# A change to a kernel

A Trainium2 kernel in raw Bass. Each change is traced through the code before it is run; then its result is given, and at the end why.

## The inputs

From the reference program:

~~~python
D_MODEL = 1024
BATCH = 1
SEQ = 256
DEPTH = 1
HEAD_DIM = 64
N_HEADS_MOBA = 8
N_HEADS_SB = 8
D_MOBA = N_HEADS_MOBA * HEAD_DIM
D_SB = N_HEADS_SB * HEAD_DIM
MOBA_BLOCK = 256
MOBA_TOP_K = 3
Q_CHUNK = 128
ROPE_THETA = 500000.0
ROPE_DIM = HEAD_DIM // 4
D_FF = 2816
FFN_RES = 0.5
EPS = 1e-6
D_IN = 3 * D_MOBA + 3 * D_SB + 2 * D_MODEL
NEG = -1e30
N_HEADS_FOX = 8
N_HEADS_DSA = 8
N_IDX_HEADS = 8
IDX_DIM = 64
TOPK_MAX = 256
Q_BLOCK = 128
N_BUCKETS = 32
MAX_DISTANCE = 128
NEG_INF = -1e30
FOX_W = N_HEADS_FOX * HEAD_DIM
DSA_W = N_HEADS_DSA * HEAD_DIM
IDX_Q_W = N_IDX_HEADS * IDX_DIM
IN_SPLITS = (FOX_W, FOX_W, FOX_W, N_HEADS_FOX,
             DSA_W, HEAD_DIM, HEAD_DIM,
             IDX_Q_W, IDX_DIM, N_IDX_HEADS,
             D_MODEL, D_MODEL)
IN_WIDTH = 3 * FOX_W + N_HEADS_FOX + DSA_W + 2 * HEAD_DIM + IDX_Q_W + IDX_DIM + N_IDX_HEADS + 2 * D_MODEL
_drawn_inputs = setup_inputs
def setup_inputs(seed=0):
    out = dict(first_inputs(seed))
    for name, value in second_inputs(seed + 1).items():
        if name != "x":
            out[name + "_2"] = value
    return out
def setup_inputs(seed=0):
    import zlib
    import numpy as np
    out = dict(_drawn_inputs(seed))
    spreads = {}
    factors = {'b_gate': 8.0,
     'ffn1_norm_2': 4.404,
     'mix_norm_2': 3.404,
     'b_forget_2': 41.151,
     'fox_q_norm_2': 8.0,
     'fox_k_norm_2': 8.0,
     'dsa_q_norm_2': 8.0,
     'dsa_k_norm_2': 8.0,
     'ffn2_norm_2': 7.235,
     'rel_bias_2': 3.108}
    for name, (base, spread) in spreads.items():
        noise = np.random.default_rng([zlib.crc32(name.encode()), seed]).standard_normal(out[name].shape)
        drawn = base * np.exp(spread * noise) if base else spread * noise
        out[name] = __import__('jax').numpy.asarray(drawn.astype(out[name].dtype))
    for name, factor in factors.items():
        out[name] = (out[name] * factor).astype(out[name].dtype)
    return out
~~~

## The kernel

This version passes the check below. Parts that the changes do not touch are left out, as marked.

~~~python
from contextlib import ExitStack
import concourse.bass as bass
from concourse import mybir
F32 = mybir.dt.float32
F32R = mybir.dt.float32r
I32 = mybir.dt.int32
ALU = mybir.AluOpType
ACT = mybir.ActivationFunctionType
AX_X = mybir.AxisListType.X
P = 128
SEQ = 256
DM = 1024
FF = 2816
HD = 64
NH = 8
HW = NH * HD
KC = DM // P
TT = SEQ // P
NB = 512
CH = 256
NCH = FF // CH
# ... lines 22 to 24 left out
SC = 384
SLOTS = 4
RAWS = 6
UNIT = 2048
DMAS = 2
WARM = (5, 3, 1)
FFN_UNITS = 2 * NCH + NCH
PROJ = 10
MIX_UNITS = 2 * PROJ + 4 + 4
BASE = {}
_n = 0
for _ph, _k in (("F0", FFN_UNITS), ("M0", MIX_UNITS), ("F1", FFN_UNITS),
                ("F2", FFN_UNITS), ("M1", MIX_UNITS), ("F3", FFN_UNITS)):
# ... lines 38 to 45 stand in the diff
NW = 208
def steps_of(phase):
    b = BASE[phase]
    if phase[0] == "F":
        s = [[b + 2 * c, b + 2 * c + 1] for c in range(NCH)]
        d = b + 2 * NCH
        return s + [[u for u in (d + i, d + i + 1) if u < d + NCH] for i in range(0, NCH, 2)]
    return [[b + 2 * j, b + 2 * j + 1] for j in range(MIX_UNITS // 2)]
PHASES = ("F0", "M0", "F1", "F2", "M1", "F3")
STEPS = [(ph, i, us) for ph in PHASES for i, us in enumerate(steps_of(ph))]
def next_units(phase, i):
    n = next(k for k, s in enumerate(STEPS) if s[:2] == (phase, i)) + 1
# ... lines 58 to 62 left out
def items_of(b):
    if b == 0:
        out = [(10, "TR", ("qa", 0)), (11, "TR", ("ka", 0)), (12, "TR", ("qa", 1)), (14, "TR", ("ka", 1))]
        out += [(t, "SM", ("moba", h)) for h, t in enumerate((13, 15, 16, 17, 19, 20, 21, 22))]
        out += [(18, "TR", ("qb", 0)), (23, "TR", ("kb", 0)), (24, "TR", ("qb", 1)), (26, "TR", ("kb", 1))]
        out += [(t, "SB", ("sb", h)) for h, t in enumerate((25, 27, 28, 30, 31, 33, 34, 36))]
    else:
        out = [(6, "TR", ("iq", 0)), (7, "TR", ("iq", 1)), (9, "TR", ("ik", 0)), (12, "CU", ())]
        out += [(t, "IX", h) for h, t in enumerate((10, 10, 11, 11, 12, 13, 13, 14))]
        out += [(16, "TR", ("fq", 0)), (17, "TR", ("dk", 0)), (18, "TR", ("fq", 1))]
        out += [(19, "TR", ("fk", 0)), (20, "TR", ("fk", 1))]
        out += [(t, "SM", ("fox", h)) for h, t in enumerate((21, 22, 23, 24, 25, 26, 27, 28))]
        out += [(29, "TR", ("dq", 0)), (30, "TR", ("dq", 1))]
        out += [(t, "SM", ("dsa", h)) for h, t in enumerate((31, 32, 33, 34, 35, 36, 37, 38))]
# ... lines 77 to 120 left out
C_ID, C_CAUSAL, C_PAST, C_ONE, C_LE, C_GE, C_ALL = 0, 128, 512, 896, 1024, 1152, 1280
def build(nc, a, out):
    ctx = ExitStack()
    with ctx:
        def sb(name, shape, dt=F32):
            return ctx.enter_context(nc.sbuf_tensor(name, shape, dt))
        def sem(name):
            return ctx.enter_context(nc.semaphore(name))
        banks = ctx.enter_context(nc.psum_tensor("banks", [P, 8, NB], F32))
        bank = [banks[:, i, :] for i in range(8)]
# ... lines 131 to 137 left out
        xT = sb("xT", [P, KC, 2, SEQ], F32R)
        xT_hi, xT_lo = xT[:, :, 0, :], xT[:, :, 1, :]
# ... lines 140 to 144 left out
        with hid:
            hT_hi = hid.enter_context(nc.sbuf_tensor("hT_hi", [P, FF // P, SEQ], F32R))
            hT_lo = hid.enter_context(nc.sbuf_tensor("hT_lo", [P, FF // P, SEQ], F32R))
        mix = ctx.enter_context(ExitStack())
        def mb(name, shape, dt=F32):
            return mix.enter_context(nc.sbuf_tensor(name, shape, dt))
# ... lines 151 to 155 left out
        rest = [mb(f"rest{i}", [P, 4, SEQ], F32R) for i in range(2)]
# ... lines 157 to 175 left out
        index, work = gate[:, 1, DM:DM + SC], gate[:, 0, DM:DM + SC]
# ... lines 177 to 192 left out
        rstd = cols(14)
# ... lines 194 to 217 left out
        gsil = [gate[:, 0, DM + t * CH:DM + (t + 1) * CH] for t in range(TT)]
        rstd_diag = gate[:, 0, 0:SEQ]
        rstd_rows = gate[:, 1, DM:DM + SEQ]
        low_part = gate[:, 0, DM:DM + NB].rearrange("p (a s) -> p a s", a=2)
        pair_rows = [gate[:, i, DM + NB:2 * DM].rearrange("p (a s) -> p a s", a=2) for i in range(2)]
# ... lines 223 to 230 left out
        lo_done = sem("lo_done")
        unit_used = sem("unit_used")
        tile_done = sem("tile_done")
# ... lines 234 to 244 left out
        gained = sem("gained")
        x_turned = sem("x_turned")
        xT_hi_done = sem("xT_hi_done")
        xT_lo_done = sem("xT_lo_done")
        squared = sem("squared")
        rstd_done = sem("rstd_done")
        silu_done = sem("silu_done")
        h_done = sem("h_done")
        h_turned = sem("h_turned")
        hT_hi_done = sem("hT_hi_done")
        hT_lo_done = sem("hT_lo_done")
        diag_done = sem("diag_done")
        rows_mm = sem("rows_mm")
        rows_copied = sem("rows_copied")
        pair_done = sem("pair_done")
        low_copied = sem("low_copied")
        pair_summed = sem("pair_summed")
        pair_scaled = sem("pair_scaled")
# ... lines 263 to 265 left out
        pair_lo = sem("pair_lo")
# ... lines 267 to 324 left out
        warm = hT_lo[:, 20:22, :]
# ... lines 326 to 328 left out
        ones = const[:, C_ONE:C_ONE + P]
# ... lines 330 to 334 left out
                 ("ffn1_w_gate_2", "ffn1_w_up_2", "ffn1_w_down_2"),
                 ("ffn2_w_gate_2", "ffn2_w_up_2", "ffn2_w_down_2")]
        branch_w = [("w_branch_moba", "w_branch_sb"), ("w_branch_a_2", "w_branch_b_2")]
        out_w = ["w_out", "w_out_2"]
        proj_at = [[512 * j for j in range(PROJ)],
                   [2184, None, 0, 512, 1024, 1544, 2768, 3280, 3792, 4304]]
        gains = ["ffn1_norm", "mix_norm", "ffn2_norm", "final_norm",
                 "ffn1_norm_2", "mix_norm_2", "ffn2_norm_2"]
        GAIN_OF = {"F0": 0, "M0": 1, "F1": 2, "Z": 3, "F2": 4, "M1": 5, "F3": 6}
        Q_FFN = [(0, 0), (0, 1), (1, 0), (1, 1)]
# ... lines 345 to 363 stand in the diff
                eng.wait_ge(tile_done, TILES[ph] + PROJ + 4 + q // 2 + 1)
            else:
                eng.wait_ge(unit_used, BASE[ph] + MIX_UNITS - 2 + 2 * (q // 2))
        def wait_chunk(eng, ph, j, tt):
            if tt == 0:
                eng.wait_ge(tile_done, TILES[ph] + j + 1)
            else:
                eng.wait_ge(unit_used, BASE[ph] + 2 * j + 2)
        def gate_half(t):
            return t[:].rearrange("p (k n) -> p k n", k=4)[:, :, 0:CH]
        def up_half(t):
            return t[:].rearrange("p (k n) -> p k n", k=4)[:, :, CH:2 * CH]
# ... lines 376 to 384 left out
        def rsqrt(eng, link, who, dst, src, n, mean):
            v, y, t = (z[:, 0:n] for z in newton[who])
            y0 = guess[who][:, 0:n]
            link(eng.tensor_scalar(v, src, mean, EPS, ALU.mult, ALU.add))
            link(eng.tensor_scalar(y0, v.bitcast(I32), -0.5, float(0x5F3759DF), ALU.mult, ALU.add))
            link(eng.tensor_scalar(v, v, -0.5, None, ALU.mult))
# ... lines 391 to 423 left out
        def _(sp):
# ... lines 425 to 427 left out
            def free(u):
                if u >= RAWS:
                    sp.wait_ge(unit_used, u - RAWS + 1)
# ... lines 431 to 455 left out
            for ph in PHASES:
                u0 = BASE[ph]
# ... lines 458 to 484 left out
            for q, (tt, n) in enumerate(Q_FFN):
                sp.wait_ge(gained, 4 * 7 + q + 1)
                sp.dma_start(out[0, tt * P:(tt + 1) * P, n * NB:(n + 1) * NB],
                             x[:, tt, n * NB:(n + 1) * NB]).then_inc(stored, 16)
            sp.wait_ge(stored, 16 * 4)
        @block.gpsimd
        def _(pool):
# ... lines 492 to 499 left out
            pool.memset(freq[:, 0:1], INV_FREQ[0]).then_inc(gained, 4)
# ... lines 501 to 511 left out
            for m in range(1, 7):
                if m >= 2:
                    pool.wait_ge(gain_in, 16 * (m - 1))
                    pool.wait_ge(gained, 4 * (5 if m == 5 else m - 1))
                pool.dma_start(gain[m % 2][:], a[gains[m]].partition_broadcast(P)).then_inc(gain_in, 16)
                if m == 1:
# ... lines 518 to 522 left out
                    pool.wait_ge(unit_used, BASE["F0"] + FFN_UNITS)
# ... lines 524 to 530 left out
                if m == 5:
                    pool.wait_ge(unit_used, BASE["F2"] + FFN_UNITS)
# ... lines 533 to 553 left out
            for h in range(NH):
                ends = cum_bias(h).rearrange("p (k s) -> p k s", k=3)[:, 0:3:2, :]
                pool.tensor_tensor(ends, ends,
                                   causal[:, 0:P].rearrange("p (o s) -> p o s", o=1).to_broadcast([P, 2, P]),
                                   ALU.add).then_inc(cum_masked, 1)
# ... lines 559 to 568 left out
            for h in range(NH):
# ... lines 570 to 572 left out
                pool.tensor_tensor(soft[h % 2][:, P:SC], sel[:, P:SC], toep[:, h, :], ALU.add).then_inc(bias_ready, 1)
        @block.scalar
        def _(act):
# ... lines 576 to 580 left out
            def split_hi(u):
                n = 4 * NW if u in (NARROW, NARROW + 1) else UNIT
                act.wait_ge(raw_in[u % RAWS], landed(u))
                if u >= SLOTS:
                    act.wait_ge(unit_used, u - SLOTS + 1)
                act.activation(w_hi[u % SLOTS][:, 0:n], raw[u % RAWS][:, 0:n], ACT.Copy).then_inc(hi_done, 1)
            def turned_hi(ph, qs):
                for q in qs:
                    tt, n = quarters(ph)[q]
                    act.wait_ge(x_turned, 4 * PREP_OF[ph] + q + 1)
                    act.activation(xT_hi[:, 4 * n:4 * n + 4, tt * P:(tt + 1) * P],
                                   bank[turn_banks(ph)[q]][:].rearrange("p (k t) -> p k t", k=4),
                                   ACT.Copy).then_inc(xT_hi_done, 1)
            def first_x_hi(j):
                act.wait_ge(x_turned, j + 1)
                for i in range(2):
                    k = 2 * j + i
                    ins = act.activation(xT_hi[:, k, :], bank[4 + j][:, i * SEQ:(i + 1) * SEQ], ACT.Copy,
                                         scale=gain_cols[:, k:k + 1])
                ins.then_inc(xT_hi_done, 1)
            def square(g, after):
                for tt in range(TT):
                    act.wait_ge(gained, after[tt])
                    if 2 * g + tt > 0:
                        act.wait_ge(squared, 2 * g + tt)
                    act.activation(gate[:, 0, 0:DM], x[:, tt, :], ACT.Square,
                                   accum_out=ss[:, 2 * g + tt:2 * g + tt + 1]).then_inc(squared, 1)
# ... lines 608 to 654 stand in the diff
                u0 = BASE[ph]
                if ph == "F0":
                    act.wait_ge(gain_copied, 1)
                    for u in range(2):
                        if u == 0:
                            first_x_hi(0)
                            first_x_hi(1)
                        else:
                            act.wait_ge(first_half[1], 16)
                            act.activation(gate_half(w_hi[1]), gate_half(raw[1]), ACT.Copy).then_inc(first_half_hi[1], 1)
                            first_x_hi(2)
                            first_x_hi(3)
                        act.wait_ge(raw_in[u], landed(u))
                        act.activation(up_half(w_hi[u]), up_half(raw[u]), ACT.Copy).then_inc(hi_done, 1)
                else:
                    turned_hi(ph, range(4))
                split_hi(u0 + 2)
# ... lines 672 to 688 stand in the diff
                    pair_round(ph, c, 1)
                    if c < NCH - 1:
                        split_hi(u0 + 6 + 2 * c)
                for s in range(NCH + 1, NCH + 6):
                    for u in next_units(ph, s):
                        split_hi(u)
                    if ph == "F0" and s == NCH + 1:
                        act.wait_ge(vrow_mm, 1)
                        act.activation(lag_rows, bank[1][0:NH, 0:SC], ACT.Copy).then_inc(vrow_sb, 1)
                    if ph == "F0" and s == NCH + 2:
# ... lines 699 to 701 left out
            def mixer(b):
                ph = ("M0", "M1")[b]
                g = GAIN_OF[ph]
                turned_hi(ph, range(4))
                split_hi(BASE[ph] + 2)
                squares(ph)
                act.preload_act_table_set("natural_log_exp_and_others")
                def r(tt):
                    return rstd[:, 2 * g + tt:2 * g + tt + 1]
                def evac(j, tts=(0, 1)):
                    def mv(dst, src, last=False):
                        ins = act.activation(dst, src, ACT.Copy, scale=r(tt))
                        if last:
                            ins.then_inc(evac_act, 1)
                    if j == 0:
                        act.wait_ge(rstd_done, g + 1)
# ... lines 718 to 739 left out
                def gate_rows(j):
# ... lines 741 to 743 left out
                    for tt in range(TT):
                        wait_chunk(act, ph, j, tt)
                        act.activation(gate[:, tt, (j - 6) * NB:(j - 5) * NB], bank[2 * (j % 2) + tt][:], ACT.Copy,
                                       scale=r(tt)).then_inc(gated, 1)
                def sum_rows(it):
                    act.wait_ge(scored, it.i + 1)
                    act.activation(ncum[:, 0:P], bank[4 + it.i % 2][0:NH, 0:P], ACT.Copy, scale=-1.0)
                    act.activation(ncum[:, P:SC], bank[4 + it.i % 2][0:NH, 0:SEQ], ACT.Copy, scale=-1.0).then_inc(read_a, 1)
                def turn(it):
# ... lines 753 to 755 left out
                    if name == "dk":
                        act.activation(dk_twice[:], S[:, 0:SEQ], ACT.Copy, scale=hg[:, 3:4]).then_inc(qk_hi, 1)
                        return
                    if name == "ik":
                        act.activation(ik_twice, S[:, 0:SEQ], ACT.Copy).then_inc(qk_hi, 1)
                        return
                    scale = scale_of(name)
# ... lines 763 to 781 left out
                def scale_probs(it):
# ... lines 783 to 785 left out
                    act.activation(e[:, P:SC], e[:, P:SC], ACT.Copy, scale=rowinv[:, k + 1:k + 2]).then_inc(scaled_a, 1)
                def finish_head(it):
# ... lines 788 to 790 left out
                    act.activation(y_cols[br][r, h // 2, :], head_bank(it)[r, 0:SEQ], ACT.Copy).then_inc(head_read, 1)
# ... lines 792 to 796 left out
                def guess_heads(k):
# ... lines 798 to 800 left out
                    act.activation(head_guess[:, c], head_guess[:, c], ACT.Exp, scale=-0.5).then_inc(heads_guessed, 1)
                def copy_turned(it):
# ... lines 803 to 805 left out
                    act.activation(probT[it.m % 2][:], head_bank(it)[:, 0:SC], ACT.Copy).then_inc(copied, 1)
# ... lines 807 to 815 left out
                def relu(it):
# ... lines 817 to 819 left out
                    act.activation(soft[it.ix % 2][:], bank[4 + it.i % 2][:, 0:SC], ACT.Relu,
                                   scale=HD ** -0.5).then_inc(read_a, 1)
                def y_round(br, n):
                    heads = [it for it in HEADS if it.b == b and branch_of(it) == br]
                    act.wait_ge(head_read, heads[4 * n + 3].m + 1)
                    if br == 1:
                        act.wait_ge(unit_used, BASE[ph] + 2 * PROJ)
# ... lines 827 to 829 left out
                    act.activation(yT_hi[br][:, k, :], y_cols[br][:, k, :], ACT.Copy).then_inc(y_hi, 1)
                for slot in range(LAST_SLOT):
# ... lines 832 to 876 left out
                    if b == 0 and slot == 13:
                        act.wait_ge(tri_in, 16)
                        act.activation(tri_r[:, P:2 * P], ones, ACT.Copy)
                        act.activation(tri_r[:, 0:P], tri_ge, ACT.Copy).then_inc(tri_done, 1)
# ... lines 881 to 892 left out
                for q, (tt, n) in enumerate(Q_MIX):
                    act.wait_ge(m_turned, 4 * b + q + 1)
                    act.activation(xT_hi[:, 4 * n:4 * n + 4, tt * P:(tt + 1) * P],
                                   bank[4 + q][:].rearrange("p (k t) -> p k t", k=4), ACT.Copy).then_inc(mT_hi, 1)
# ... lines 897 to 909 left out
        def _(dve):
# ... lines 911 to 915 left out
            def split_lo(u):
                n = 4 * NW if u in (NARROW, NARROW + 1) else UNIT
                dve.wait_ge(hi_done, u + 1)
                r = u % RAWS
                dve.tensor_tensor(w_lo[r][:, 0:n], raw[r][:, 0:n], w_hi[u % SLOTS][:, 0:n], ALU.subtract).then_inc(lo_done, 1)
            def residual(ph, q):
# ... lines 922 to 931 left out
                dve.tensor_tensor(xg[:, tt, c], x[:, tt, c], w, ALU.mult).then_inc(gained, 1)
            def turned_lo(ph, q):
                tt, n = quarters(ph)[q]
                dve.wait_ge(xT_hi_done, 4 * PREP_OF[ph] + q + 1)
                t = slice(tt * P, (tt + 1) * P)
                dve.tensor_tensor(xT_lo[:, 4 * n:4 * n + 4, t],
                                  bank[turn_banks(ph)[q]][:].rearrange("p (k t) -> p k t", k=4),
                                  xT_hi[:, 4 * n:4 * n + 4, t], ALU.subtract).then_inc(xT_lo_done, 1)
            def first_x_lo(j):
                dve.wait_ge(xT_hi_done, j + 1)
# ... lines 942 to 945 left out
                ins.then_inc(xT_lo_done, 1)
            def seam(ph):
# ... lines 948 to 952 left out
                if ph == "F0":
# ... lines 954 to 956 left out
                    dve.tensor_copy(gain_cols, bank[2][:, 0:KC]).then_inc(gain_copied, 1)
                    dve.wait_ge(gain_copied, 1)
                    for u in range(2):
# ... lines 960 to 968 left out
                        dve.tensor_tensor(up_half(w_lo[u]), up_half(raw[u]), up_half(w_hi[u]), ALU.subtract)\
                            .then_inc(lo_done, 1)
                    return
                order = ("r0", "r1", "r2", "l0", "l1", "r3", "l2", "l3") if quarters(ph) == Q_MIX else \
# ... lines 973 to 975 left out
            def rms(g):
                dve.wait_ge(squared, 2 * (g + 1))
                rsqrt(dve, link, 0, rstd[:, 2 * g:2 * g + 2], ss[:, 2 * g:2 * g + 2], 2, 1.0 / DM).then_inc(rstd_done, 1)
                dve.wait_ge(rstd_done, g + 1)
            def two_norms():
                r3, r4 = rstd[:, 6:8], rstd[:, 8:10]
                for tt in range(TT):
                    dve.wait_ge(squared, 6 + tt + 1)
                    dve.tensor_tensor(x[:, tt, :], x[:, tt, :], gain[1][:], ALU.mult).then_inc(gained, 2)
                dve.wait_ge(squared, 8)
                link(dve.tensor_scalar(mean_sq, ss[:, 6:8], 1.0 / DM, EPS, ALU.mult, ALU.add))
                link(dve.reciprocal(mean_sq, mean_sq))
                split_lo(BASE["F2"] + 3)
                dve.wait_ge(squared, 10)
                link(dve.tensor_tensor(ss[:, 8:10], ss[:, 8:10], mean_sq, ALU.mult))
                rsqrt(dve, link, 0, rstd[:, 6:10], ss[:, 6:10], 4, 1.0 / DM).then_inc(rstd_done, 1)
                dve.wait_ge(rstd_done, 4)
                dve.tensor_tensor(r4, r4, r3, ALU.mult).then_inc(rstd_done, 1)
                dve.wait_ge(rstd_done, 5)
            def scale_x():
# ... lines 996 to 1008 stand in the diff
                if ph == "F0":
                    dve.wait_ge(ident_in, 16)
                for tt in range(TT):
                    dve.tensor_scalar(rstd_diag[:, tt * P:(tt + 1) * P], ident, rstd[:, 2 * g + tt:2 * g + tt + 1],
# ... lines 1013 to 1034 stand in the diff
            def ffn(ph):
                u0 = BASE[ph]
                seam(ph)
                split_lo(u0 + 2)
                if ph == "F2":
                    two_norms()
# ... lines 1041 to 1058 stand in the diff
                for s in range(NCH + 1, NCH + 6):
                    for u in next_units(ph, s):
                        split_lo(u)
                    if ph == "F0" and s == NCH + 1:
                        angles()
                    if ph == "F2" and s == NCH + 1:
                        scale_x()
            def angles():
                dve.wait_ge(pos_in, 32)
                dve.wait_ge(freq_set, 1)
# ... lines 1069 to 1074 left out
                for part in (-6.28125, -0.0019350051879882812, -3.0199159819567953e-07):
                    link(dve.scalar_tensor_tensor(sinr, cosr, part, sinr, ALU.mult, ALU.add))
                link(dve.tensor_scalar(sinr, sinr, 3.1415925, -3.1415925, ALU.min, ALU.max))
                link(dve.scalar_tensor_tensor(cosr, sinr, -1.0, sinr, ALU.mult, ALU.max))
                dve.tensor_scalar(cosr, cosr, -1.0, 1.5707963267948966, ALU.mult, ALU.add).then_inc(ang_done, 1)
            def mixer(b):
                ph = ("M0", "M1")[b]
                g = GAIN_OF[ph]
                u0 = BASE[ph]
                seam(ph)
                split_lo(u0 + 2)
                rms(g)
                dve.wait_ge(const_in, 32)
                def rotate():
# ... lines 1089 to 1092 left out
                    for tt in range(TT):
# ... lines 1094 to 1102 left out
                        dve.tensor_tensor(x2, t[2], t[3], ALU.add).then_inc(rows_ready, 1)
                def mean_heads(k):
                    c = norm_part(k)
                    rows = head_sums[:, c][:, 0:16].rearrange("p (t h) -> p t h", t=TT)
# ... lines 1107 to 1148 left out
                def gate_rows(j):
                    for tt in range(TT):
# ... lines 1151 to 1153 left out
                        dve.scalar_tensor_tensor(gate[:, tt, (j - 6) * NB:(j - 5) * NB], bank[2 * (j % 2) + tt][:],
                                                 rstd[:, 2 * g + tt:2 * g + tt + 1], b_row[j % 2][:],
                                                 ALU.mult, ALU.add).then_inc(evac_dve, 1)
# ... lines 1157 to 1184 left out
                def sb_clamp(it):
# ... lines 1186 to 1191 left out
                    dve.tensor_tensor(s[:], bank[4 + it.i % 2][:, 0:SC], past, ALU.add).then_inc(read_d, 1)
# ... lines 1193 to 1228 left out
                def select(tt):
# ... lines 1230 to 1240 left out
                    dve.tensor_tensor(sel[:, c], sel[:, c], causal[:, c], ALU.add).then_inc(selected, 1)
                def turn_rest(it):
# ... lines 1243 to 1257 left out
                    scale = scale_of(name)
# ... lines 1259 to 1271 left out
                def merge(br, qs=range(4)):
                    for q in qs:
                        tt, n = Q_MIX[q]
                        if tt == 0:
                            dve.wait_ge(tile_done, TILES[ph] + PROJ + 2 * br + n + 1)
                        else:
                            dve.wait_ge(unit_used, BASE[ph] + 20 + 2 * br + n + 1)
# ... lines 1279 to 1352 left out
                def merged_lo(q):
# ... lines 1354 to 1356 left out
                    dve.tensor_tensor(xT_lo[:, 4 * n:4 * n + 4, t],
                                      bank[4 + q][:].rearrange("p (k t) -> p k t", k=4),
                                      xT_hi[:, 4 * n:4 * n + 4, t], ALU.subtract).then_inc(mT_lo, 1)
# ... lines 1360 to 1376 left out
            for q, (tt, n) in enumerate(Q_FFN):
                c = slice(n * NB, (n + 1) * NB)
                wait_quarter(dve, "F3", q)
                dve.scalar_tensor_tensor(x[:, tt, c], acc_bank("F3", tt, n)[:], half_rstd[:, tt:tt + 1], x[:, tt, c],
                                         ALU.mult, ALU.add).then_inc(gained, 1)
        @block.tensor
        def _(pe):
# ... lines 1384 to 1387 left out
            def rows(u, width, k4, col=0, n=NB):
                o = k4 * width + col
                return w_hi[u % SLOTS][:, o:o + n], w_lo[u % RAWS][:, o:o + n]
            def four(u, tt, dst, k0, first, last, n=NB, hi=xT_hi, lo=xT_lo):
                for k4 in range(4):
                    mh, ml = rows(u, n, k4, 0, n)
                    m = three(dst, lambda z, k=k0 + k4: z[:, k, tt * P:(tt + 1) * P], hi, lo, mh, ml,
                              first and k4 == 0, last and k4 == 3)
                return m
            def turn_x(ph, q):
                tt, n = quarters(ph)[q]
                pe.wait_ge(gained, 4 * (3 if ph == "F2" else GAIN_OF[ph]) + q + 1)
                for k in range(4):
                    ins = pe.transpose(bank[turn_banks(ph)[q]][:, k * P:(k + 1) * P],
                                       xg[:, tt, n * NB + k * P:n * NB + (k + 1) * P], ident)
                ins.then_inc(x_turned, 1)
# ... lines 1404 to 1407 left out
            def warm_up():
# ... lines 1409 to 1413 left out
                pe.transpose(bank[2][:, 0:KC], gain_rows, ident[0:KC, 0:KC]).then_inc(row_spread, 1)
# ... lines 1415 to 1425 left out
            def first_columns(hf, s):
                c = slice(s * CH, (s + 1) * CH)
                for term in range(3):
                    if term == 0 and s == 0:
                        pe.wait_ge(first_half_hi[hf], 1)
                    elif term == 0:
                        pe.wait_ge(hi_done, hf + 1)
                    elif term == 1 and s == 0:
                        pe.wait_ge(first_half_lo, hf + 1)
                    elif term == 1:
                        pe.wait_ge(lo_done, hf + 1)
                    for j in (2 * hf, 2 * hf + 1):
                        if term == 0:
                            pe.wait_ge(xT_hi_done, j + 1)
                        if term == 2:
                            pe.wait_ge(xT_lo_done, j + 1)
                        for tt in range(TT):
                            for k in (2 * j, 2 * j + 1):
                                mh, ml = rows(hf, NB, k - 4 * hf, s * CH, CH)
                                m = pe.matmul(bank[tt][:, c], (xT_lo if term == 2 else xT_hi)[:, k, tt * P:(tt + 1) * P],
                                              ml if term == 1 else mh, start=k == 0 and s == 0 and term == 0,
                                              stop=k == KC - 1 and s == 1 and term == 2)
                            if hf == 1 and s == 1 and term == 2 and j == 3 and tt == 0:
                                m.then_inc(tile_done, 1)
                if s == 1:
                    m.then_inc(unit_used, 1)
            def begin(ph, batch):
                if ph == "F0":
                    warm_up()
                    first_turn(0)
                    for _ in range(WARM[2]):
                        zeros()
                    first_columns(0, 0)
                    first_turn(1)
                    first_columns(0, 1)
# ... lines 1461 to 1538 stand in the diff
                            mh, ml = rows(u, DM, k, n * NB)
                            m = three(acc_bank(ph, tt, n)[:], lambda z: z[:, 2 * d + k, tt * P:(tt + 1) * P],
                                      hT_hi, hT_lo, mh, ml, d == 0 and k == 0, d == NCH - 1 and k == 1)
                        if d == NCH - 1 and q < 3:
                            m.then_inc(tile_done, 1)
# ... lines 1544 to 1550 stand in the diff
                ph = ("M0", "M1")[b]
                u0 = BASE[ph]
                if b == 0:
                    pe.wait_ge(const_in, 32)
                    pe.wait_ge(vrow_sb, 1)
                def score_bank(it):
                    if it.i >= 2:
                        was = FLAT[it.i - 2]
                        pe.wait_ge(read_sem(was), was.read)
                    return bank[4 + it.i % 2]
                def read_sem(was):
                    return read_d if was.reader == "d" else read_a
                def sum_rows(it):
# ... lines 1564 to 1566 left out
                    pe.matmul(S[0:NH, P:SEQ], lgf[:, 0:8], ones, start=True, stop=False)
                    pe.matmul(S[0:NH, P:SEQ], lgf[:, 8:16], tri_le, start=False, stop=True).then_inc(scored, 1)
                def turn(it):
# ... lines 1570 to 1575 left out
                    elif name == "iq":
                        pe.wait_ge(evac_act, 14)
                    elif name == "ik":
                        pe.wait_ge(evac_act, 16)
                    elif name == "dq":
# ... lines 1581 to 1584 left out
                    if name in ("dk", "ik"):
                        rows = dk_rows[:] if name == "dk" else xg[:, :, 640:768]
# ... lines 1587 to 1659 left out
                def project(j, hf, tt):
                    u = u0 + 2 * j + hf
                    pe.wait_ge(lo_done, u + 1)
                    n = NB if proj_at[b][j] is not None else NW
                    if j == 0:
                        pe.wait_ge(xT_lo_done, 4 * PREP_OF[ph] + quarters(ph).index((tt, hf)) + 1)
# ... lines 1666 to 1673 left out
                    if tt == 1:
                        m.then_inc(unit_used, 1)
                    elif hf == 1:
                        m.then_inc(tile_done, 1)
                def branch(br, q):
                    n, tt = divmod(q, 2)
                    u = u0 + 20 + 2 * br + n
                    pe.wait_ge(lo_done, u + 1)
# ... lines 1682 to 1685 left out
                    for k4 in range(4):
                        if q == 0 and k4 % 2 == 0:
                            pe.wait_ge(y_lo, 4 * b + 2 * br + k4 // 2 + 1)
                        mh, ml = rows(u, NB, k4)
                        m = three(bank[2 * n + tt][:], lambda z: z[:, k4, tt * P:(tt + 1) * P], yT_hi[br], yT_lo[br],
                                  mh, ml, k4 == 0, k4 == 3)
                    m.then_inc(unit_used if tt else tile_done, 1)
# ... lines 1693 to 1720 left out
                def output(n, hf, tt):
                    u = u0 + 24 + 2 * n + hf
                    pe.wait_ge(lo_done, u + 1)
                    pe.wait_ge(mT_lo, 4 * b + Q_MIX.index((tt, hf)) + 1)
                    m = four(u, tt, bank[2 * n + tt][:], 4 * hf, hf == 0, hf == 1)
                    if tt == 1:
                        m.then_inc(unit_used, 1)
                    elif hf == 1:
                        m.then_inc(tile_done, 1)
# ... lines 1730 to 1787 left out
~~~

## The check

Each version is built for the chip and then run in the instruction-level simulator with its race detector on. The run must end, and the outputs must be finite and agree with the reference within bounds. A version can fail by a data race, a semaphore race, a deadlock, NaN or inf, wrong values, a read of memory that it has not written, or a refusal by the build. The simulator fills memory that was never written with NaN and refuses most reads of bytes that still belong to an earlier tile.

## Change 1, to the kernel above

~~~diff
--- before.py
+++ after.py
@@ -38,8 +38,9 @@
     BASE[_ph] = _n
     _n += _k
 UNITS = _n
-TILES = {"F0": 0, "M0": 4, "F1": 20, "F2": 24, "M1": 28, "F3": 44}
-PAIRS = 2 * (NCH - 1)
+TILES = {"F0": 0, "M0": 4, "F1": 20, "F2": 23, "M1": 26, "F3": 42}
+FIRST = {"F0": 1, "F1": 0, "F2": 0, "F3": 0}
+PAIRS = {"F0": 0, "F1": 2 * NCH - 2, "F2": 4 * NCH - 2, "F3": 6 * NCH - 2}
 FFN_OF = {"F0": 0, "F1": 1, "F2": 2, "F3": 3}
 PREP_OF = {"F0": 0, "M0": 1, "F1": 2, "F2": 3, "M1": 4, "F3": 5}
 NARROW = BASE["M1"] + 2
@@ -345,19 +346,22 @@
         Q_MIX = [(0, 0), (1, 0), (0, 1), (1, 1)]
         PREV = dict(zip(PHASES[1:], PHASES))
         NEXT = dict(zip(PHASES, PHASES[1:]))
-        EARLY = {"M0": 1, "F1": 2, "F2": 1, "M1": 1, "F3": 2}
         def quarters(ph):
-            return Q_MIX if ph in ("F0", "F1", "F3") else Q_FFN
+            return Q_MIX if ph[0] == "F" else Q_FFN
+        def down_quarters(ph):
+            return quarters(NEXT[ph]) if ph in NEXT else Q_FFN
         def turn_banks(ph):
-            return [4, 5, 6, 7] if ph in ("F0", "F1", "F3") else [0, 1, 6, 7]
+            return {"M": [0, 1, 2, 3], "F": [4, 6, 5, 7] if ph == "F2" else [4, 5, 6, 7]}[ph[0]]
         def acc_bank(ph, tt, n):
-            return bank[2 + 2 * tt + n] if ph[0] == "F" else bank[2 * n + tt]
+            return bank[4 + 2 * tt + n] if ph[0] == "F" else bank[2 * n + tt]
         def pair_banks(c, p):
-            return (2 if c % 2 else 0) + (2 * p if c % 2 else 6 * p)
+            return 4 * (c % 2) + 2 * p
+        def pairs_before(ph, c):
+            return PAIRS[ph] + 2 * (c - FIRST[ph])
         def wait_quarter(eng, ph, q):
             if ph[0] == "F":
                 if q < 3:
-                    eng.wait_ge(tile_done, TILES[ph] + 1 + q + 1)
+                    eng.wait_ge(tile_done, TILES[ph] + FIRST[ph] + q + 1)
                 else:
                     eng.wait_ge(unit_used, BASE[ph] + FFN_UNITS)
             elif q % 2 == 0:
@@ -608,47 +612,45 @@
             def squares(ph):
                 g = GAIN_OF[ph]
                 if ph == "F2":
-                    square(3, (14, 16))
+                    square(3, (15, 16))
                     split_hi(BASE[ph] + 3)
                     square(4, (18, 20))
                 elif quarters(ph) == Q_MIX:
                     square(g, (4 * g + 3, 4 * g + 4))
                 else:
                     square(g, (4 * g + 2, 4 * g + 4))
-            def silu(ph):
+            def first_silu():
                 for tt in range(TT):
                     if tt == 0:
-                        act.wait_ge(tile_done, TILES[ph] + 1)
+                        act.wait_ge(tile_done, 1)
                     else:
-                        act.wait_ge(unit_used, BASE[ph] + 2)
-                    g = GAIN_OF[ph]
-                    act.activation(gsil[tt], bank[tt][:, 0:CH], ACT.Silu,
-                                   scale=rstd[:, 2 * g + tt:2 * g + tt + 1]).then_inc(silu_done, 1)
-            def hidden_hi(ph):
-                act.wait_ge(h_turned, FFN_OF[ph] + 1)
-                act.activation(hT_hi[:, 0:2, :], bank[6].rearrange("p (k t) -> p k t", k=2), ACT.Copy).then_inc(hT_hi_done, 1)
+                        act.wait_ge(unit_used, 2)
+                    act.activation(gsil[tt], bank[tt][:, 0:CH], ACT.Silu, scale=rstd[:, tt:tt + 1]).then_inc(silu_done, 1)
+            def first_hidden_hi():
+                act.wait_ge(h_turned, 1)
+                act.activation(hT_hi[:, 0:2, :], bank[2].rearrange("p (k t) -> p k t", k=2), ACT.Copy).then_inc(hT_hi_done, 1)
             def rstd_rows_in(ph):
                 act.wait_ge(rows_mm, FFN_OF[ph] + 1)
-                act.activation(rstd_rows, bank[7][:, 0:SEQ], ACT.Copy).then_inc(rows_copied, 1)
+                act.activation(rstd_rows, bank[3][:, 0:SEQ], ACT.Copy).then_inc(rows_copied, 1)
             def low(ph, c, p):
-                n = PAIRS * FFN_OF[ph] + 2 * (c - 1) + p
+                n = pairs_before(ph, c) + p
                 if p == 0:
-                    act.wait_ge(pair_done, (NCH - 1) * FFN_OF[ph] + c)
+                    act.wait_ge(pair_done, n // 2 + 1)
                 else:
                     act.wait_ge(unit_used, BASE[ph] + 2 * c + 2)
-                if n % PAIRS:
+                if n:
                     act.wait_ge(pair_summed, n)
                 else:
-                    act.wait_ge(h_done, 2 * FFN_OF[ph] + 2)
+                    act.wait_ge(h_done, 2)
                 b = pair_banks(c, p)
                 act.activation(low_part, banks[:, b:b + 2, SEQ:NB], ACT.Copy).then_inc(low_copied, 1)
             def pair_gate(ph, c, p):
-                n = PAIRS * FFN_OF[ph] + 2 * (c - 1) + p
+                n = pairs_before(ph, c) + p
                 act.wait_ge(pair_scaled, n + 1)
                 r = pair_rows[p][:, 0, :]
                 act.activation(r, r, ACT.Silu).then_inc(pair_silu, 1)
             def pair_round(ph, c, p):
-                n = PAIRS * FFN_OF[ph] + 2 * (c - 1) + p
+                n = pairs_before(ph, c) + p
                 act.wait_ge(pair_h, n + 1)
                 act.activation(hT_hi[:, 2 * c + p, :], pair_rows[p][:, 0, :], ACT.Copy).then_inc(pair_hi, 1)
             def ffn(ph):
@@ -672,17 +674,24 @@
                 squares(ph)
                 if ph != "F2":
                     split_hi(u0 + 3)
-                act.wait_ge(rstd_done, GAIN_OF[ph] + 1)
-                silu(ph)
-                split_hi(u0 + 4)
-                hidden_hi(ph)
-                split_hi(u0 + 5)
-                rstd_rows_in(ph)
-                split_hi(u0 + 6)
-                for c in range(1, NCH):
+                if ph == "F0":
+                    act.wait_ge(rstd_done, 1)
+                    first_silu()
+                    split_hi(u0 + 4)
+                    first_hidden_hi()
+                    split_hi(u0 + 5)
+                    rstd_rows_in(ph)
+                    split_hi(u0 + 6)
+                else:
+                    split_hi(u0 + 4)
+                for c in range(FIRST[ph], NCH):
                     low(ph, c, 0)
-                    pair_gate(ph, c, 0)
+                    if c > 0:
+                        pair_gate(ph, c, 0)
                     low(ph, c, 1)
+                    if c == 0:
+                        rstd_rows_in(ph)
+                        pair_gate(ph, c, 0)
                     pair_round(ph, c, 0)
                     pair_gate(ph, c, 1)
                     split_hi(u0 + 5 + 2 * c)
@@ -996,13 +1005,13 @@
                 for tt in range(TT):
                     ins = dve.tensor_scalar(x[:, tt, :], x[:, tt, :], rstd[:, 6 + tt:7 + tt], None, ALU.mult)
                 link(ins)
-            def hidden(ph):
+            def first_hidden():
                 for tt in range(TT):
-                    dve.wait_ge(silu_done, 2 * FFN_OF[ph] + tt + 1)
+                    dve.wait_ge(silu_done, tt + 1)
                     dve.tensor_tensor(hs[tt], bank[tt][:, CH:2 * CH], gsil[tt], ALU.mult).then_inc(h_done, 1)
-            def hidden_lo(ph):
-                dve.wait_ge(hT_hi_done, FFN_OF[ph] + 1)
-                dve.tensor_tensor(hT_lo[:, 0:2, :], bank[6].rearrange("p (k t) -> p k t", k=2),
+            def first_hidden_lo():
+                dve.wait_ge(hT_hi_done, 1)
+                dve.tensor_tensor(hT_lo[:, 0:2, :], bank[2].rearrange("p (k t) -> p k t", k=2),
                                   hT_hi[:, 0:2, :], ALU.subtract).then_inc(hT_lo_done, 1)
             def spread_rstd(ph):
                 g = GAIN_OF[ph]
@@ -1013,22 +1022,24 @@
                                       None, ALU.mult).then_inc(diag_done, 1)
                 link(dve.tensor_scalar(half_rstd, rstd[:, 2 * g:2 * g + 2], 0.5, None, ALU.mult))
             def pair_sum(ph, c, p):
-                n = PAIRS * FFN_OF[ph] + 2 * (c - 1) + p
+                n = pairs_before(ph, c) + p
                 dve.wait_ge(low_copied, n + 1)
-                if n % PAIRS == 0:
+                b = pair_banks(c, p)
+                dve.tensor_tensor(pair_rows[p], banks[:, b:b + 2, 0:SEQ], low_part, ALU.add).then_inc(pair_summed, 1)
+            def pair_scale(ph, c, p):
+                n = pairs_before(ph, c) + p
+                if c == FIRST[ph]:
                     dve.wait_ge(rows_copied, FFN_OF[ph] + 1)
-                b = pair_banks(c, p)
-                r = pair_rows[p]
-                dve.tensor_tensor(r, banks[:, b:b + 2, 0:SEQ], low_part, ALU.add).then_inc(pair_summed, 1)
                 dve.wait_ge(pair_summed, n + 1)
-                dve.tensor_tensor(r[:, 0, :], r[:, 0, :], rstd_rows, ALU.mult).then_inc(pair_scaled, 1)
+                r = pair_rows[p][:, 0, :]
+                dve.tensor_tensor(r, r, rstd_rows, ALU.mult).then_inc(pair_scaled, 1)
             def pair_hidden(ph, c, p):
-                n = PAIRS * FFN_OF[ph] + 2 * (c - 1) + p
+                n = pairs_before(ph, c) + p
                 dve.wait_ge(pair_silu, n + 1)
                 r = pair_rows[p]
                 dve.tensor_tensor(r[:, 0, :], r[:, 0, :], r[:, 1, :], ALU.mult).then_inc(pair_h, 1)
             def pair_rest(ph, c, p):
-                n = PAIRS * FFN_OF[ph] + 2 * (c - 1) + p
+                n = pairs_before(ph, c) + p
                 dve.wait_ge(pair_hi, n + 1)
                 k = 2 * c + p
                 dve.tensor_tensor(hT_lo[:, k, :], pair_rows[p][:, 0, :], hT_hi[:, k, :], ALU.subtract).then_inc(pair_lo, 1)
@@ -1041,18 +1052,27 @@
                 else:
                     rms(GAIN_OF[ph])
                 spread_rstd(ph)
-                if ph != "F2":
+                if ph == "F0":
                     split_lo(u0 + 3)
-                hidden(ph)
-                split_lo(u0 + 4)
-                hidden_lo(ph)
-                split_lo(u0 + 5)
-                for c in range(1, NCH):
-                    pair_sum(ph, c, 0)
+                    first_hidden()
+                    split_lo(u0 + 4)
+                    first_hidden_lo()
+                    split_lo(u0 + 5)
+                else:
+                    pair_sum(ph, 0, 0)
+                    pair_sum(ph, 0, 1)
+                    if ph != "F2":
+                        split_lo(u0 + 3)
+                for c in range(FIRST[ph], NCH):
+                    if c:
+                        pair_sum(ph, c, 0)
+                    pair_scale(ph, c, 0)
                     pair_hidden(ph, c, 0)
                     split_lo(u0 + 4 + 2 * c)
                     pair_rest(ph, c, 0)
-                    pair_sum(ph, c, 1)
+                    if c:
+                        pair_sum(ph, c, 1)
+                    pair_scale(ph, c, 1)
                     pair_hidden(ph, c, 1)
                     split_lo(u0 + 5 + 2 * c)
                     pair_rest(ph, c, 1)
@@ -1461,78 +1481,109 @@
                     first_columns(1, 0)
                     first_columns(1, 1)
                     return
-                turn_x(ph, EARLY[ph])
+                turn_x(ph, 1)
                 batch(0, 0)
-                for q in range(EARLY[ph] + 1, 4):
+                for q in range(2, 4):
                     turn_x(ph, q)
                 batch(0, 1)
                 batch(1, 0)
                 batch(1, 1)
-            def chunk_tile(ph, c, hf, tt):
-                m = four(BASE[ph] + 2 * c + hf, tt, bank[2 * (c % 2) + tt][:], 4 * hf, hf == 0, hf == 1)
-                if tt == 1:
-                    m.then_inc(unit_used, 1)
-                elif hf == 1:
-                    m.then_inc(tile_done, 1)
-            def first_chunk(ph, tt, hf):
-                pe.wait_ge(lo_done, BASE[ph] + hf + 1)
-                pe.wait_ge(xT_lo_done, 4 * PREP_OF[ph] + quarters(ph).index((tt, hf)) + 1)
-                chunk_tile(ph, 0, hf, tt)
-            def pair_chunk(ph, c, hf):
-                f = FFN_OF[ph]
-                u = BASE[ph] + 2 * c + hf
+            def pair_products(ph, c, hf, p, low):
+                u, b = BASE[ph] + 2 * c + hf, pair_banks(c, p)
+                for s in range(2):
+                    for k4 in range(4):
+                        k = 4 * hf + k4
+                        mh, ml = rows(u, NB, k4, s * CH + p * P, P)
+                        first = k == 0 and low == (c == 0)
+                        if low:
+                            m = pe.matmul(bank[b + s][:, 0:SEQ], ml, xT_hi[:, k, :], start=first, stop=False,
+                                          skip_group_check=c == 0)
+                        else:
+                            m = pe.matmul(bank[b + s], mh, xT[:, k].rearrange("p a s -> p (a s)"), start=first,
+                                          stop=k == KC - 1, skip_group_check=c == 0)
+                return m
+            def pair_free(ph, c, p):
+                if c >= FIRST[ph] + 2:
+                    pe.wait_ge(pair_summed, pairs_before(ph, c - 2) + p + 1)
+                elif c == 2 and p == 0:
+                    pe.wait_ge(h_done, 2)
+                elif c == 2:
+                    pe.wait_ge(hT_lo_done, 1)
+                if c == 2 and p == 1:
+                    pe.wait_ge(rows_copied, FFN_OF[ph] + 1)
+            def pair_chunk(ph, c):
+                u = BASE[ph] + 2 * c
                 pe.wait_ge(lo_done, u + 1)
                 for p in range(2):
-                    if hf == 0:
-                        if c >= 3:
-                            pe.wait_ge(pair_summed, PAIRS * f + 2 * (c - 3) + p + 1)
-                        elif c == 2 and p == 0:
-                            pe.wait_ge(h_done, 2 * f + 2)
-                        elif c == 2:
-                            pe.wait_ge(hT_lo_done, f + 1)
-                            pe.wait_ge(rows_copied, f + 1)
-                    b = pair_banks(c, p)
-                    for rest in ((False, True) if hf == 0 else (True, False)):
-                        for s in range(2):
-                            for k4 in range(4):
-                                k = 4 * hf + k4
-                                mh, ml = rows(u, NB, k4, s * CH + p * P, P)
-                                if rest:
-                                    m = pe.matmul(bank[b + s][:, 0:SEQ], ml, xT_hi[:, k, :], start=False, stop=False)
-                                else:
-                                    m = pe.matmul(bank[b + s], mh, xT[:, k].rearrange("p a s -> p (a s)"),
-                                                  start=k == 0, stop=k == KC - 1)
-                    if hf == 1 and p == 0:
-                        m.then_inc(pair_done, 1)
-                    if ph == "F2" and c == 1 and hf == 1 and p == 0:
-                        turn_hidden(ph)
+                    pair_free(ph, c, p)
+                    pair_products(ph, c, 0, p, False)
+                if c == 1 and ph != "F2":
+                    spread_rows(ph)
+                for p in range(2):
+                    m = pair_products(ph, c, 0, p, True)
                 m.then_inc(unit_used, 1)
-            def turn_hidden(ph):
-                f = FFN_OF[ph]
+                pair_second(ph, c)
+            def pair_second(ph, c):
+                pe.wait_ge(lo_done, BASE[ph] + 2 * c + 2)
+                for p in range(2):
+                    pair_products(ph, c, 1, p, True)
+                pair_products(ph, c, 1, 0, False).then_inc(pair_done, 1)
+                if c == 1 and ph == "F2":
+                    spread_rows(ph)
+                pair_products(ph, c, 1, 1, False).then_inc(unit_used, 1)
+            def first_pairs(ph):
+                u, x0 = BASE[ph], 4 * PREP_OF[ph]
+                turn_x(ph, 2 if ph != "F2" else 1)
+                if ph == "F2":
+                    turn_x(ph, 2)
+                pe.wait_ge(lo_done, u + 1)
+                pe.wait_ge(xT_hi_done, x0 + 2)
+                for p in range(2):
+                    if p:
+                        pe.wait_ge(gained, 4 * (3 if ph == "F2" else GAIN_OF[ph]) + 4)
+                    pair_products(ph, 0, 0, p, True)
+                turn_x(ph, 3)
+                pe.wait_ge(xT_lo_done, x0 + 2)
+                for p in range(2):
+                    m = pair_products(ph, 0, 0, p, False)
+                m.then_inc(unit_used, 1)
+                pe.wait_ge(lo_done, u + 2)
+                pe.wait_ge(xT_lo_done, x0 + 4)
+                pair_products(ph, 0, 1, 0, True)
+                pair_products(ph, 0, 1, 0, False).then_inc(pair_done, 1)
+                pair_products(ph, 0, 1, 1, False)
+                pair_products(ph, 0, 1, 1, True).then_inc(unit_used, 1)
+            def turn_hidden():
                 for tt in range(TT):
-                    pe.wait_ge(h_done, 2 * f + tt + 1)
+                    pe.wait_ge(h_done, tt + 1)
                     for k in range(2):
-                        ins = pe.transpose(bank[6][:, k * SEQ + tt * P:k * SEQ + (tt + 1) * P],
+                        ins = pe.transpose(bank[2][:, k * SEQ + tt * P:k * SEQ + (tt + 1) * P],
                                            hs[tt][:, k * P:(k + 1) * P], ident)
                 ins.then_inc(h_turned, 1)
-                pe.wait_ge(diag_done, 2 * f + 2)
-                pe.matmul(bank[7][:, 0:SEQ], ones, rstd_diag, start=True, stop=True).then_inc(rows_mm, 1)
+            def spread_rows(ph):
+                if ph == "F0":
+                    turn_hidden()
+                else:
+                    pe.wait_ge(pair_summed, PAIRS[ph] + 2)
+                pe.wait_ge(diag_done, 2 * FFN_OF[ph] + 2)
+                pe.matmul(bank[3][:, 0:SEQ], ones, rstd_diag, start=True, stop=True).then_inc(rows_mm, 1)
             def ffn(ph):
-                begin(ph, lambda tt, hf: first_chunk(ph, tt, hf))
+                if ph == "F0":
+                    begin(ph, None)
+                else:
+                    first_pairs(ph)
                 for c in range(1, NCH):
-                    pair_chunk(ph, c, 0)
-                    if c == 1 and ph != "F2":
-                        turn_hidden(ph)
-                    pair_chunk(ph, c, 1)
+                    pair_chunk(ph, c)
                 for d in range(NCH):
                     u = BASE[ph] + 2 * NCH + d
                     pe.wait_ge(lo_done, u + 1)
+                    if d < FIRST[ph]:
+                        pe.wait_ge(hT_lo_done, 1)
+                    else:
+                        pe.wait_ge(pair_lo, pairs_before(ph, d) + 2)
                     if d == 0:
-                        pe.wait_ge(hT_lo_done, FFN_OF[ph] + 1)
-                        pe.wait_ge(pair_summed, PAIRS * FFN_OF[ph] + PAIRS - 2)
-                    else:
-                        pe.wait_ge(pair_lo, PAIRS * FFN_OF[ph] + 2 * d)
-                    for q, (tt, n) in enumerate(Q_FFN):
+                        pe.wait_ge(pair_summed, pairs_before(ph, NCH - 1))
+                    for q, (tt, n) in enumerate(down_quarters(ph)):
                         if d == NCH - 1 and q == 3 and ph in NEXT:
                             turn_x(NEXT[ph], 0)
                         for k in range(2):
@@ -1544,7 +1595,7 @@
                     m.then_inc(unit_used, 1)
                     if ph == "F0" and d == 1:
                         pe.wait_ge(table_in, 32)
-                        pe.wait_ge(pair_summed, PAIRS - 1)
+                        pe.wait_ge(pair_summed, pairs_before(ph, NCH - 1) + 1)
                         pe.matmul(bank[1][0:NH, 0:SC], lgt[0:32, 0:NH], onehot, start=True, stop=True)\
                             .then_inc(vrow_mm, 1)
             def mixer(b):
~~~

### Trace

1. The hunks, in order.
   - Constants: `TILES` loses one count for each of F1 and F2, in the entries after them. `FIRST` and a per-phase `PAIRS` appear.
   - Maps: F2 takes `Q_MIX`; mixers turn into banks 0-3, FFNs into 4-7; accumulators move to banks 4-7; pairs use `4 * (c % 2) + 2 * p`.
   - ACT: silu and hidden become F0 only, with bank 2 for hidden and bank 3 for the rstd rows; later FFNs run chunk 0 as pairs.
   - DVE: `pair_sum` is split from `pair_scale`; chunk 0 sums come first.
   - PE: `first_pairs`, `pair_products`, `pair_free`, `spread_rows` replace the old chunk code; the down loop uses `down_quarters`.

2. Counts. `tile_done` in F0 is 1 from `first_columns` plus 3 from the down loop, 4. M0 gives 10 + 4 + 2 = 16, so F1 starts at 20. F1 adds 3 (23), F2 adds 3 (26), M1 adds 16 (42). These match `TILES`. Pairs: F0 has chunks 1-10, 20 pairs, and `PAIRS["F1"]` = 2*11-2 = 20; then 42 and 64, each 22 more. `pair_done` rises once per chunk: 10 after F0, so F1 chunk 0 waits for 20 // 2 + 1 = 11, exactly its own increment.

3. Does has_written survive the reversed order at chunk 0? `first = k == 0 and low == (c == 0)`. At c=0 the low product at k=0 has start and writes columns 0:256 of bank b+s. The Trainium skill's PSUM page says this clears the bits of the whole 2 KiB bank. The wide product follows without start: it adds on 0:256 and overwrites on 256:512 at its first touch. Every (p, s) has its own bank. For c≥1 the wide product starts and low adds. For p=1, hf=1 at c=0, low follows the wide stop; `skip_group_check=c == 0` is passed, and `last_mm` has no effect on the data. The arithmetic is right.

4. Are banks 0-3 free for chunk 0 of F1? M0's output lies in `bank[2 * n + tt]`. Residual order `Q_MIX` is (0,0), (1,0), (0,1), (1,1), hence banks 0, 1, 2, 3, taking the left-out residual to read `acc_bank` of the previous phase. p=0 writes banks 0,1 after `pe.wait_ge(xT_hi_done, x0 + 2)`; those copies follow turns 0 and 1, which follow `gained` for r0 and r1. p=1 writes banks 2,3 after `gained` ≥ 4*2+4 = 12, meaning r3. Closed. In F2 the old content is F1 chunk 10, and d=10 waited for all its `pair_lo`.

5. Operands of chunk 0. hf=0 needs k 0-3 for both token tiles: q=0 and q=1 under `Q_MIX`. `xT_hi_done` x0+2 covers low, `xT_lo_done` x0+2 covers the wide one, and x0+4 covers hf=1. Weights are covered by `lo_done` u+1 and u+2.

6. F2's turns. F1's down order is `quarters("F2")`, so q=1 finishes (1,0), bank 6, and q=2 finishes (0,1), bank 5. `turn_banks` is [4, 6, 5, 7], so each turn lands in the bank its own residual has just read. `square(3, (15, 16))`: tt=0 is complete after three residuals, 12+3 = 15.

7. Can the start of F1 deadlock? PE: turn 2 (needs r2), low p=0, r3, low p=1, turn 3, wide. DVE: r0, r1, r2, l0, l1, r3, l2, l3; l0 and l1 need turns 0 and 1. For F2, turn 0 is in the down loop and turn 1 comes first in `first_pairs`. For F1 and F3 turns 0 and 1 belong to the mixer, whose lines are left out; the old `EARLY` value 2 agrees. ACT reaches `split_hi(u0 + 4)`, needing `unit_used` u0+1, which unit u0 gives. No cycle.

8. Chunk 0 against `spread_rows`. PE in chunk 1 waits for `pair_summed` 22; ACT does low 0, low 1, then `rstd_rows_in`; DVE does both `pair_sum` calls before `pair_scale` asks for `rows_copied`. The two sums need only `low_copied`, so the chain ends. `pair_gate(ph, 0, 0)` follows `rstd_rows_in` on ACT, in the same order. In F2 the spread comes after `pair_done` of chunk 1 and needs `lo_done` u0+4, given by `split_lo(BASE["F2"] + 3)` in `two_norms`, ahead of the sums.

9. Ring order. ACT in F1: u0+2, 3, 4, then 5, 6 in c=0, 7, 8 in c=1, 25 in c=10. DVE: 2, 3, then 4, 5, then 6, 7. In F0: 4, 5, 6 and then 7 on ACT; 3, 4, 5 and then 6 on DVE. Middle trip: ACT's `split_hi(u0 + 6 + 2 * c)` needs chunk c+1's first unit, which needs sums of chunk c-1, already made. Last: u0+25 needs `unit_used` u0+22, all chunks. Good.

10. Bank reuse in the chunks. F1 chunk 1 writes banks 4-7, the turn banks, after `xT_lo_done` x0+4. Chunk 2 waits for sums of chunk 0 and, at p=1, `rows_copied` for bank 3. F0: chunk 2 p=0 waits for `h_done` 2 (banks 0,1), p=1 for `hT_lo_done` 1 and `rows_copied`; chunk 3 waits for `pair_summed` 1 and 2. The down loop at d=0 waits for 18 in F0: chunk 9, banks 4-7.

11. Mixer turns in banks 0-3. `turn_x("M0", 0)` uses bank 0 at d=10, after chunk 10 is summed. Bank 1 also holds `vrow_mm`; its matmul waits for `pair_summed` 19, and the mixer waits for `vrow_sb` before turn 1. Could j=0 overwrite an unread turn? tt=0 writes bank 0 after xT_lo of q=0; tt=1 writes bank 1 after q=2's. Banks 2,3 go to j=1, behind batch (1,1), which waits for all four.

12. SBUF. `low_part` covers the old `gsil` columns: in F0 n=0 waits for `h_done` 2, otherwise `pair_summed` n. `pair_rows` is rewritten by `pair_sum` after `pair_rest` of the chunk before, itself behind `pair_hi`. `rstd_diag` is written after `rms` waits for `squared`. `pair_scale` waits for `pair_summed` n+1 ahead of its same-engine read, as the Trainium skill's VectorE page asks for. hT columns 0 and 1 in F1 come from `pair_round` and `pair_rest` at c=0, and d=0 waits for `pair_lo` 22.

13. Weighing. No fault turns up. The riskiest new access is the chunk 0 write into banks 2,3 while residuals drain the mixer's output; `pe.wait_ge(gained, ... + 4)` closes it. Remaining doubt: left-out users of the removed names and the builder's handling of `skip_group_check`. The forecast is a pass.

Verdict before the run: it passes the check (chance of passing: 83 in 100).

### Result

The version passed the check. It also gave the right result on a Trainium2 chip.

## Why change 1 passed

A near version failed with a data race:

~~~text
PsumBankConflict: PSUM bank conflict (core 0): PE WRITE(banks) and the earlier DVE READ(banks) both use PSUM bank 0, partitions 0-31, and nothing orders them: the earlier instruction is DVE instruction #526 and engine PE is only synchronized with DVE instructions through #525.
Prior Instruction I-3652 : DVE TensorTensor wait:S[xT_hi_done]>=13 out=[dt.float32r@xT_set+256:[[4096, 128], [512, 4], [1, 128]]] in=[dt.float32@banks_set:[[4096, 128], [1, 512]], dt.float32r@xT_set:[[4096, 128], [512, 4], [1, 128]]] op=AluOpType.subtract  update:S[xT_lo_done]++1
[cut]
~~~

From that version to this one:

~~~diff
--- before.py
+++ after.py
@@ -352,5 +352,5 @@
             return quarters(NEXT[ph]) if ph in NEXT else Q_FFN
         def turn_banks(ph):
-            return {"M": [0, 1, 2, 3], "F": [0, 1, 4, 6] if ph == "F2" else [4, 5, 6, 7]}[ph[0]]
+            return {"M": [0, 1, 2, 3], "F": [4, 6, 5, 7] if ph == "F2" else [4, 5, 6, 7]}[ph[0]]
         def acc_bank(ph, tt, n):
             return bank[4 + 2 * tt + n] if ph[0] == "F" else bank[2 * n + tt]
~~~

The tightest spot is the first product of `first_pairs("F2")`. With p=0 and low it writes banks 0 and 1 after `pe.wait_ge(xT_hi_done, x0 + 2)`. That wait covers ACT's copies of quarters 0 and 1 out of the turn banks. It does not cover DVE's `turned_lo`, which reads the same turn banks again. PE waits for `xT_lo_done` only later, before the wide products.

The starting write is therefore safe only if no turned quarter lies in banks 0 and 1. In this version `turn_banks` gives F2 `[4, 6, 5, 7]`, so both copies and subtractions read banks 4-7. PE next writes those banks in chunk 1, after `pe.wait_ge(xT_lo_done, x0 + 4)`.

The near version had `[0, 1, 4, 6]` for F2, which put quarter 0 in bank 0. The message shows that read: a subtract waiting `xT_hi_done` >= 13, which is 4*3+0+1, so F2 quarter 0, with out `xT_set+256`, the low half. PE was synchronized with DVE only through #525, while the read is #526. The PE write is likely the chunk 0 low product into bank 0.

The rule comes from the message: two engines must not use one PSUM bank and quadrant unordered. The Trainium skill's PSUM page states the same hazard.

The trace in hindsight. Steps 4, 6 and 10 decided it: chunk 0 takes banks 0-3, F2 turns into [4, 6, 5, 7], and banks 4-7 are rewritten after `xT_lo_done` x0+4. Step 10 says this for F1 only, though the same lines serve F2. Step 13 picked another risk, the residual drain of banks 2,3.

Step 12 is false for F2 in "`rstd_diag` is written after `rms` waits for `squared`": F2 calls `two_norms`, which waits for `squared` 10.

Step 4 assumed the left-out residual, step 7 the mixer's turns 0 and 1, and step 11 the left-out part of `project`. The pass settles the builder's acceptance of `skip_group_check` and the doubt over left-out users of removed names.

To carry over. When a change lets PE start writing PSUM banks after only one reader's semaphore, list every engine that reads the turned data and check that the other reader's banks lie elsewhere or are waited for first.
